# A change to a kernel

A Trainium2 kernel in raw Bass. Each change is traced through the code before it is run; then its result is given, and at the end why.

## The inputs

From the reference program:

~~~python
D_MODEL = 1024
BATCH = 1
SEQ = 512
DEPTH = 2
CHUNK = 64
N_MIXERS = 2
EPS = 1e-6
SSD_EXPAND = 2
SSD_D_INNER = SSD_EXPAND * D_MODEL
SSD_HEAD_DIM = 64
SSD_N_HEADS = SSD_D_INNER // SSD_HEAD_DIM
SSD_N_GROUPS = 8
SSD_HEADS_PER_GROUP = SSD_N_HEADS // SSD_N_GROUPS
SSD_D_STATE = 128
SSD_CONV_W = 4
SSD_BC_DIM = SSD_N_GROUPS * SSD_D_STATE
SSD_CONV_DIM = SSD_D_INNER + 2 * SSD_BC_DIM
SSD_IN_DIM = SSD_D_INNER + SSD_CONV_DIM + SSD_N_HEADS
SC_WIDTH = D_MODEL
SC_CONV_W = 3
FFN_HIDDEN = 2816
FFN_CONV_W = 3
N_SSD_LAYERS = (DEPTH + 1) // 2
N_SC_LAYERS = DEPTH // 2
kernel_name = "hybrid_ssd_shortconv_convffn_sandwich"
_drawn_inputs = setup_inputs
def setup_inputs(seed: int = 0) -> dict:
    key = jax.random.key(seed)
    ks = jax.random.split(key, 20)
    f32 = jnp.float32
    nrm = lambda k, shape, s: jax.random.normal(k, shape, f32) * s
    x = jax.random.normal(ks[0], (BATCH, SEQ, D_MODEL), f32)
    gains = lambda k: 1.0 + nrm(k, (DEPTH, D_MODEL), 0.02)
    dt0 = jnp.exp(jax.random.uniform(ks[8], (N_SSD_LAYERS, SSD_N_HEADS), f32,
                                     np.float32(np.log(1e-3)), np.float32(np.log(1e-1))))
    return {
        "x": x,
        "mix_pre_g": gains(ks[1]),
        "mix_post_g": gains(ks[2]),
        "ffn_pre_g": gains(ks[3]),
        "ffn_post_g": gains(ks[4]),
        "ssd_w_in": nrm(ks[5], (N_SSD_LAYERS, D_MODEL, SSD_IN_DIM), D_MODEL ** -0.5),
        "ssd_conv_w": nrm(ks[6], (N_SSD_LAYERS, SSD_CONV_W, SSD_CONV_DIM), SSD_CONV_W ** -0.5),
        "ssd_conv_b": nrm(ks[7], (N_SSD_LAYERS, SSD_CONV_DIM), 0.01),
        "ssd_dt_bias": dt0 + jnp.log(-jnp.expm1(-dt0)),
        "ssd_A_log": jnp.log(jax.random.uniform(ks[9], (N_SSD_LAYERS, SSD_N_HEADS), f32, 1.0, 16.0)),
        "ssd_D": 1.0 + nrm(ks[10], (N_SSD_LAYERS, SSD_N_HEADS), 0.1),
        "ssd_norm_w": 1.0 + nrm(ks[11], (N_SSD_LAYERS, SSD_D_INNER), 0.02),
        "ssd_w_out": nrm(ks[12], (N_SSD_LAYERS, SSD_D_INNER, D_MODEL), SSD_D_INNER ** -0.5),
        "sc_w_in": nrm(ks[13], (N_SC_LAYERS, D_MODEL, 3 * SC_WIDTH), D_MODEL ** -0.5),
        "sc_conv_w": nrm(ks[14], (N_SC_LAYERS, SC_CONV_W, SC_WIDTH), SC_CONV_W ** -0.5),
        "sc_w_out": nrm(ks[15], (N_SC_LAYERS, SC_WIDTH, D_MODEL), SC_WIDTH ** -0.5),
        "ffn_w_up": nrm(ks[16], (DEPTH, D_MODEL, 2 * FFN_HIDDEN), D_MODEL ** -0.5),
        "ffn_conv_w": nrm(ks[17], (DEPTH, FFN_CONV_W, FFN_HIDDEN), FFN_CONV_W ** -0.5),
        "ffn_conv_b": nrm(ks[18], (DEPTH, FFN_HIDDEN), 0.01),
        "ffn_w_down": nrm(ks[19], (DEPTH, FFN_HIDDEN, D_MODEL), FFN_HIDDEN ** -0.5),
    }
def setup_inputs(seed=0):
    import zlib
    import numpy as np
    out = dict(_drawn_inputs(seed))
    spreads = {}
    factors = {'ffn_post_g': 3.155, 'ssd_conv_b': 3.454, 'ffn_conv_b': 6.286}
    for name, (base, spread) in spreads.items():
        noise = np.random.default_rng([zlib.crc32(name.encode()), seed]).standard_normal(out[name].shape)
        drawn = base * np.exp(spread * noise) if base else spread * noise
        out[name] = __import__('jax').numpy.asarray(drawn.astype(out[name].dtype))
    for name, factor in factors.items():
        out[name] = (out[name] * factor).astype(out[name].dtype)
    return out
~~~

## The kernel

This version passes the check below. Parts that the changes do not touch are left out, as marked.

~~~python
from contextlib import ExitStack, contextmanager
import concourse.bass as bass
from concourse import mybir
F32 = mybir.dt.float32
F32R = mybir.dt.float32r
ALU = mybir.AluOpType
ACT = mybir.ActivationFunctionType
P = 128
EPS = 1e-6
KT = 8
class Tally:
    def __init__(self):
        self.start, self.count, self.per, self.i = 0, 0, 0, None
    def now(self):
        n = self.start + self.count
        return n if self.i is None else self.i * self.per + n
    def up(self, n=1):
        self.count += n
        return self.now()
@contextmanager
def turns(engine, first, end, per):
    for t in per:
        t.start, t.count = t.start + t.count - first * per[t], 0
    with engine.Fori(first, end) as i:
        for t, n in per.items():
            t.i, t.per = i, n
        yield i
        for n, t in enumerate(per):
            assert t.count == t.per, (n, t.count, t.per)
    for t in per:
        t.start, t.count, t.i = t.start + end * t.per, 0, None
def build(nc, x, mix_pre_g, mix_post_g, ffn_pre_g, ffn_post_g, ssd_w_in, ssd_conv_w, ssd_conv_b,
          ssd_dt_bias, ssd_A_log, ssd_D, ssd_norm_w, ssd_w_out, sc_w_in, sc_conv_w, sc_w_out,
          ffn_w_up, ffn_conv_w, ffn_conv_b, ffn_w_down, out):
    _, T, D = x.shape
    C = T // P
    DT = D // P
    DEPTH = mix_pre_g.shape[0]
    INNER = ssd_norm_w.shape[1]
    IT = INNER // P
    HEADS = ssd_D.shape[1]
    GROUPS = 8
    HG = HEADS // GROUPS
    XG = IT // GROUPS
    HX = HG // XG
    HD = P // HX
    STATE = P
    SSD_CW = ssd_conv_w.shape[1]
# ... lines 49 to 51 left out
    HIDDEN = ffn_conv_b.shape[1]
    FT = HIDDEN // P
    CW = ffn_conv_w.shape[1]
    DOWN = [KT, KT, FT - 2 * KT]
# ... lines 56 to 86 left out
    ROWS = [max(at + s.shape[0] for at, s in page) for page in PAGES]
# ... lines 88 to 97 left out
    acs_dram = nc.dram_tensor("acs_dram", [HEADS, T], F32, kind="Internal").ap()
    ctx = ExitStack()
    with ctx:
        def sb(name, shape, dt=F32, stack=ctx):
            return stack.enter_context(nc.sbuf_tensor(name, shape, dt))
        def sem(name):
            return ctx.enter_context(nc.semaphore(name))
        bank = [ctx.enter_context(nc.psum_tensor(f"bank{n}", [P, 512], F32)) for n in range(8)]
        xs = sb("xs", [P, DT, T])
        h_hi, h_lo = sb("h_hi", [P, DT, T], F32R), sb("h_lo", [P, DT, T], F32R)
        w_raw = sb("w_raw", [P, 2, KT, P])
        w_hi, w_lo = sb("w_hi", [P, 2, KT, P], F32R), sb("w_lo", [P, 2, KT, P], F32R)
        ident, ones, tri = sb("ident", [P, P]), sb("ones", [P, P]), sb("tri", [P, P])
        par = sb("par", [P, 4, P])
# ... lines 112 to 117 stand in the diff
            pages = sb("pages", [P, 4, P], stack=start)
        with ExitStack() as ssd:
            y_hi, y_lo = sb("y_hi", [P, IT, T], F32R, ssd), sb("y_lo", [P, IT, T], F32R, ssd)
            acs_tok, dt_tok = sb("acs_tok", [P, C, HEADS], stack=ssd), sb("dt_tok", [P, C, HEADS], stack=ssd)
            d_col = sb("d_col", [P, IT], stack=ssd)
            acs_b = sb("acs_b", [P, HG, T], stack=ssd)
            mask = sb("mask", [P, HG, T], stack=ssd)
            feat = sb("feat", [P, 4, T], stack=ssd)
            pad = sb("pad", [P, 2, SSD_CW - 1 + T], stack=ssd)
            cbm = sb("cbm", [P, T], stack=ssd)
# ... lines 128 to 143 left out
        with ExitStack() as rest:
            hid_hi, hid_lo = sb("hid_hi", [P, FT, T], F32R, rest), sb("hid_lo", [P, FT, T], F32R, rest)
            m = sb("m", [P, DT, T], stack=rest)
            cpad = sb("cpad", [P, CW - 1 + T], stack=rest)
            acc, side, gated = (sb(n, [P, T], stack=rest) for n in ("acc", "side", "gated"))
        with ExitStack() as end:
            out_tok = sb("out_tok", [P, C, D], stack=end)
        x_landed = [sem(f"x_landed{c}") for c in range(C)]
        params_landed, small_landed = sem("params_landed"), sem("small_landed")
        raw_landed = [sem("raw_landed0"), sem("raw_landed1")]
        acs_stored, acs_landed, out_stored = sem("acs_stored"), sem("acs_landed"), sem("out_stored")
        w_hi_done, w_lo_done, unit_done = sem("w_hi_done"), sem("w_lo_done"), sem("unit_done")
        consts_done, x_squared, r_tok_root, r_tok_done = (sem(n) for n in ("consts_done", "x_squared", "r_tok_root", "r_tok_done"))
        xn_ready = sem("xn_ready")
# ... lines 158 to 170 stand in the diff
        out_turned, out_ready = sem("out_turned"), sem("out_ready")
        def one(page_col):
            return par[:, page_col[0], bass.ds(page_col[1], 1)]
        block = ctx.enter_context(nc.Block())
        @block.sync
        def _(sp):
            lo = Tally()
            def load(src, kt=KT, slot=0, free=True):
                n = lo.up()
                if free:
                    sp.wait_ge(w_lo_done, n - 2)
                sp.dma_start(w_raw[:, slot, 0:kt, :], src).then_inc(raw_landed[slot], 16)
            for c in range(C):
                sp.dma_start(x_tok[:, c, :], x[0, c * P:(c + 1) * P, :]).then_inc(x_landed[c], 16)
# ... lines 185 to 231 left out
        def _(pool):
# ... lines 233 to 242 left out
            norms = 0
# ... lines 244 to 255 left out
        def _(act):
            hi, lands, units = Tally(), [Tally(), Tally()], Tally()
            sq, conv, silu, acc_n, gate_n = Tally(), Tally(), Tally(), Tally(), Tally()
            xd, mm_norm, side = Tally(), Tally(), Tally()
            def split(kt=KT):
                slot = hi.count % 2
                n = hi.up()
                act.wait_ge(raw_landed[slot], 16 * lands[slot].up())
                if units.i is not None or units.now() > 0:
                    act.wait_ge(unit_done, units.now())
                nc.scalar.activation(w_hi[:, slot, 0:kt, :], w_raw[:, slot, 0:kt, :], ACT.Copy).then_inc(w_hi_done, 1)
            def unit_ends(kt=KT):
                units.up()
                if kt:
                    split(kt)
                else:
                    act.wait_ge(unit_done, units.now())
            SPLITS = {hi: 1, units: 1, lands[0]: 0.5, lands[1]: 0.5}
            def per(n, **more):
                return {t: int(k * n) for t, k in SPLITS.items()}
# ... lines 276 to 284 stand in the diff
            act.wait_ge(consts_done, 1)
            act.wait_ge(x_squared, C)
            nc.scalar.activation(r_tok[:], sum_sq[:], ACT.Sqrt, bias=eps[:], scale=1.0 / D).then_inc(r_tok_root, 1)
            act.wait_ge(pages_turned, 1)
            for n in range(4):
                last = nc.scalar.copy(par[:, n, 0:ROWS[n]], bank[6][:, n * P:n * P + ROWS[n]])
            last.then_inc(par_done, 1)
# ... lines 292 to 294 left out
            for k in range(DT):
                act.wait_ge(xn_done, k + 1)
                nc.scalar.activation(h_hi[:, k, :], bank[2 + k % 4][:], ACT.Copy, scale=one(col_gain(MIX_PRE, 0, k))).then_inc(h_hi_done, 1)
            split()
            split()
            act.wait_ge(dt_vec, 1)
            nc.scalar.activation(dt_e[:], dt_u[:], ACT.Abs).then_inc(dt_act, 1)
            act.wait_ge(dt_act, 1)
            nc.scalar.activation(dt_e[:], dt_e[:], ACT.Exp, scale=-1.0).then_inc(dt_act, 1)
# ... lines 304 to 316 stand in the diff
                if slot is not None:
                    act.wait_ge(conv_step, conv.now())
                u = mm_of(f)
                nc.scalar.copy(pad[:, f % 2, SSD_CW - 1:], u)
                nc.scalar.activation(feat[:, f, :], u, ACT.Identity, bias=one(col_ssd_b(page_tile)),
                                     scale=one(col_ssd_w(SSD_CW - 1, page_tile))).then_inc(evicted, 1)
# ... lines 323 to 327 left out
            seg, bt, st, ymm, yst = Tally(), Tally(), Tally(), Tally(), Tally()
            exps = Tally()
            exps.up()
            with turns(act, 0, GROUPS, per(6) | {conv: 12, seg: 1, bt: 2, st: 2, yst: 10, sq: 2, exps: EXPS}) as g:
# ... lines 332 to 334 left out
                for j in range(XG):
                    for h in range(HX):
                        rows = slice(h * HD, (h + 1) * HD)
# ... lines 338 to 351 left out
                for j in range(XG):
                    unit_ends()
                    nc.scalar.activation(z_act[:, j, :], bank[j % 2][:], ACT.Silu).then_inc(evicted, 1)
                act.wait_ge(states_mm, st.up())
                nc.scalar.copy(prev[:, 0, :], bank[6][:, 0:HG * HD]).then_inc(prev0_done, 1)
                st.up()
                for j in range(XG):
                    act.wait_ge(y_step, yst.up(4))
                    nc.scalar.activation(y_hi[:, bass.ds(g * XG + j, 1), :], feat[:, 2 + j, :], ACT.Copy,
                                         scale=one(col_norm_w(g * XG + j))).then_inc(y_hi_done, 1)
                    square_of(feat[:, 2 + j, :])
                    yst.up()
            md = Tally()
            def out_proj(o, first):
                for j in range(2):
# ... lines 367 to 373 stand in the diff
            out_proj(0, True)
# ... lines 375 to 381 stand in the diff
                    act.wait_ge(summed, sq.up())
                    nc.scalar.activation(h_hi[:, bass.ds(k, 1), :], xs[:, bass.ds(k, 1), :], ACT.Copy,
                                         scale=one(col_gain(which, layer, k))).then_inc(h_hi_done, 1)
                    nc.scalar.activation(square[:], xs[:, bass.ds(k, 1), :], ACT.Square).then_inc(squared, 1)
            def ffn_up(layer, t, first):
# ... lines 387 to 399 stand in the diff
                for j in range(2):
                    unit_ends(DOWN[2])
                    unit_ends(0 if last and j else DOWN[0])
                    unit_ends(0 if last and j else DOWN[1])
                    nc.scalar.copy(m[:, bass.ds(2 * o + j, 1), :], bank[4 + j][:]).then_inc(m_done, 1)
                    md.up()
                    square_of(bank[4 + j][:])
            for layer in range(DEPTH):
                if layer == 1:
                    boundary(1, MIX_PRE)
# ... lines 410 to 418 stand in the diff
                            unit_ends()
                            conv.up(CW - 1)
                            act.wait_ge(side_step, side.up(3))
                            nc.scalar.activation(hid_hi[:, bass.ds(2 * i + j, 1), :], gated[:], ACT.Copy).then_inc(hid_hi_done, 1)
                    sc_in(0, True)
                    with turns(act, 1, WT // 2, per(6) | {gate_n: 2, conv: 4, side: 6}) as i:
                        sc_in(i, False)
                    sq.up()
                    with turns(act, 0, DT // 4, per(4) | {md: 4, sq: 4}) as i:
                        for j in range(4):
                            unit_ends()
                            nc.scalar.copy(m[:, bass.ds(4 * i + j, 1), :], bank[j][:]).then_inc(m_done, 1)
# ... lines 431 to 433 left out
                ffn_up(layer, 0, True)
                with turns(act, 1, FT // 2, per(4) | {gate_n: 2, conv: 4, side: 4}) as t:
                    ffn_up(layer, t, False)
                sq.up()
                last_turn = 1 if layer == DEPTH - 1 else 0
                with turns(act, 0, DT // 2 - last_turn, per(6) | {md: 2, sq: 2}) as o:
# ... lines 440 to 453 stand in the diff
                dve.wait_ge(w_hi_done, lo.up())
                nc.vector.tensor_tensor(w_lo[:, slot, 0:kt, :], w_raw[:, slot, 0:kt, :],
                                        w_hi[:, slot, 0:kt, :].bitcast(F32), ALU.subtract).then_inc(w_lo_done, 1)
            def unit_ends(kt=KT):
# ... lines 458 to 467 stand in the diff
            for c in range(C):
                nc.vector.tensor_scalar(xn_tok[:, c, :], x_tok[:, c, :], r_tok[:, c:c + 1], None, ALU.mult).then_inc(xn_ready, 1)
            dve.wait_ge(wdt_split, 1)
            nc.vector.tensor_tensor(wdt_lo[:], wdt_raw[:], wdt_hi[:].bitcast(F32), ALU.subtract).then_inc(wdt_split, 1)
            dve.wait_ge(par_done, 1)
            for k in range(DT):
                dve.wait_ge(h_hi_done, hh.up())
                nc.vector.scalar_tensor_tensor(out=h_lo[:, k, :], in0=bank[2 + k % 4][:], scalar=one(col_gain(MIX_PRE, 0, k)),
                                               in1=h_hi[:, k, :].bitcast(F32), op0=ALU.mult, op1=ALU.subtract).then_inc(h_lo_done, 1)
# ... lines 477 to 480 left out
            nc.vector.tensor_tensor(dt_u[:].rearrange(flat, c=C), bank[6][:, 0:C * HEADS].rearrange(flat, c=C),
                                    dt_bias_b[:].unsqueeze(1).to_broadcast([P, C, HEADS]), ALU.add).then_inc(dt_vec, 1)
# ... lines 483 to 486 left out
            nc.vector.scalar_tensor_tensor(out=a_tok[:].rearrange(flat, c=C), in0=dt_tok[:], scalar=-1.0,
                                           in1=a_log_b[:].unsqueeze(1).to_broadcast([P, C, HEADS]),
                                           op0=ALU.mult, op1=ALU.mult).then_inc(dt_vec, 1)
            nc.vector.memset(pad[:, :, 0:SSD_CW - 1], 0.0).then_inc(pads_done, 1)
            dve.wait_ge(small_landed, 64)
            for h in range(HX):
                nc.vector.tensor_copy(d_col[h * HD:(h + 1) * HD, :], d_b[h * HD:(h + 1) * HD, :].rearrange("p (t h) -> p h t", h=HX)[:, h, :])
# ... lines 494 to 500 stand in the diff
            def conv(f, page_tile):
                unit_ends()
                dve.wait_ge(evicted, ev.up())
                for tap in range(SSD_CW - 1):
                    if tap:
                        dve.wait_ge(conv_step, cs.now())
                    nc.vector.scalar_tensor_tensor(out=feat[:, f, :], in0=pad[:, f % 2, tap:tap + T],
                                                   scalar=one(col_ssd_w(tap, page_tile)), in1=feat[:, f, :],
                                                   op0=ALU.mult, op1=ALU.add).then_inc(conv_step, 1)
                    cs.up()
            def by_head(ap):
                return ap.rearrange("p (h e) -> p h e", e=HD)
            with turns(dve, 0, GROUPS, {lo: 6, units: 6, ev: 6, cs: 12, al: 1, sd: 1, ex: EXPS, cb: 1, ms: 2, xt: 2,
                                        st: 2, p0: 1, ss: 4, ym: 2, ys: 10, yh: 2}) as g:
# ... lines 515 to 519 left out
                for h in range(HG):
                    for c in range(C):
                        span = slice(c * P, (c + 1) * P)
                        last = nc.vector.tensor_scalar(mask[:, h, span], acs_b[:, h, span], acs_tok[:, c, bass.ds(g * HG + h, 1)],
# ... lines 524 to 564 left out
                for j in range(XG):
                    dve.wait_ge(y_mm, ym.up())
                    nc.vector.tensor_tensor(e_row[:, j, :], e_row[:, j, :], bank[2 + j][:, P:], ALU.mult).then_inc(y_step, 1)
                    nc.vector.scalar_tensor_tensor(out=feat[:, 2 + j, :], in0=feat[:, 2 + j, :],
                                                   scalar=d_col[:, bass.ds(g * XG + j, 1)], in1=bank[4 + j][:],
                                                   op0=ALU.mult, op1=ALU.add).then_inc(y_step, 1)
                    dve.wait_ge(y_step, ys.up(2))
                    nc.vector.tensor_tensor(feat[:, 2 + j, P:], feat[:, 2 + j, P:], e_row[:, j, :], ALU.add).then_inc(y_step, 1)
                    dve.wait_ge(y_step, ys.up())
                    nc.vector.tensor_tensor(feat[:, 2 + j, :], feat[:, 2 + j, :], z_act[:, j, :], ALU.mult).then_inc(y_step, 1)
                    ys.up()
                    dve.wait_ge(y_hi_done, yh.up())
                    nc.vector.scalar_tensor_tensor(out=y_lo[:, bass.ds(g * XG + j, 1), :], in0=feat[:, 2 + j:3 + j, :],
                                                   scalar=one(col_norm_w(g * XG + j)), in1=y_hi[:, bass.ds(g * XG + j, 1), :].bitcast(F32),
                                                   op0=ALU.mult, op1=ALU.subtract).then_inc(y_step, 1)
                    ys.up()
            def out_proj(o, first):
                for j in range(2):
# ... lines 583 to 589 stand in the diff
                    mdn.up()
            out_proj(0, True)
            with turns(dve, 1, DT // 2, {lo: 4, units: 4, mdn: 2}) as o:
                out_proj(o, False)
# ... lines 594 to 606 stand in the diff
                    nc.vector.scalar_tensor_tensor(out=h_lo[:, bass.ds(k, 1), :], in0=xs[:, bass.ds(k, 1), :],
                                                   scalar=one(col_gain(pre[1], pre[0], k)), in1=h_hi[:, bass.ds(k, 1), :].bitcast(F32),
                                                   op0=ALU.mult, op1=ALU.subtract).then_inc(h_lo_done, 1)
                residual(post[0], post[1], 0)
                with turns(dve, 1, DT, {scaled: 1, xdn: 1, hh: 1}) as k:
# ... lines 612 to 614 left out
            hd, ac, sl, st2 = Tally(), Tally(), Tally(), Tally()
            sl.up(4 * GROUPS)
            def conv_taps(cols):
                dve.wait_ge(acc_done, ac.up())
                for tap in range(CW - 1):
                    if tap:
                        dve.wait_ge(conv_step, cs.now())
                    nc.vector.scalar_tensor_tensor(out=acc[:], in0=cpad[:, tap:tap + T], scalar=one(cols(tap)), in1=acc[:],
                                                   op0=ALU.mult, op1=ALU.add).then_inc(conv_step, 1)
                    cs.up()
            def low_hidden(t):
                dve.wait_ge(hid_hi_done, hd.up())
                nc.vector.tensor_tensor(hid_lo[:, bass.ds(t, 1), :], gated[:].unsqueeze(1), hid_hi[:, bass.ds(t, 1), :].bitcast(F32),
                                        ALU.subtract).then_inc(hid_lo_done, 1)
            def ffn_up(layer, t, first):
# ... lines 630 to 640 stand in the diff
                    dve.wait_ge(silu_done, sl.up())
                    nc.vector.tensor_tensor(gated[:], side[:], acc[:], ALU.mult).then_inc(side_step, 1)
                    st2.up()
                    low_hidden(2 * t + j)
            def sc_in(i, first):
# ... lines 646 to 658 stand in the diff
                    unit_ends()
                    dve.wait_ge(unit_done, units.now())
                    nc.vector.tensor_tensor(side[:], bank[3 * j + 2][:], r_pre[:], ALU.mult).then_inc(side_step, 1)
                    dve.wait_ge(side_step, st2.up())
                    dve.wait_ge(conv_step, cs.now())
                    nc.vector.tensor_tensor(gated[:], side[:], acc[:], ALU.mult).then_inc(side_step, 1)
                    st2.up()
                    low_hidden(2 * i + j)
            for layer in range(DEPTH):
                if layer == 1:
                    boundary((0, FFN_POST), (1, MIX_PRE))
                    sc_in(0, True)
                    with turns(dve, 1, WT // 2, {lo: 6, units: 6, cs: 4, ac: 2, hd: 2, st2: 6}) as i:
                        sc_in(i, False)
# ... lines 673 to 676 left out
                else:
                    nc.vector.memset(cpad[:, 0:CW - 1], 0.0).then_inc(pads_done, 1)
                    dve.wait_ge(pads_done, 2)
                boundary((layer, MIX_POST), (layer, FFN_PRE))
                ffn_up(layer, 0, True)
                with turns(dve, 1, FT // 2, {lo: 4, units: 4, cs: 4, ac: 2, hd: 2, st2: 4, sl: 2}) as t:
                    ffn_up(layer, t, False)
                last_turn = 1 if layer == DEPTH - 1 else 0
                with turns(dve, 0, DT // 2 - last_turn, {lo: 6, units: 6}):
                    for n in range(6):
                        unit_ends(DOWN[(n + 2) % 3])
                if last_turn:
# ... lines 689 to 718 stand in the diff
                last = nc.tensor.transpose(bank[6][:, n * P:n * P + ROWS[n]], pages[0:ROWS[n], n, :], ident[0:ROWS[n], 0:ROWS[n]])
            last.then_inc(pages_turned, 1)
            pe.wait_ge(xn_ready, C)
            for k in range(DT):
                if k >= 4:
                    pe.wait_ge(h_lo_done, k - 3)
# ... lines 725 to 730 stand in the diff
            for c in range(C):
                for k in range(DT):
                    span = slice(c * P, (c + 1) * P)
# ... lines 734 to 762 stand in the diff
                    last = nc.tensor.matmul(bank[2][:, span], feat[:, 0, span], feat[:, 1, span], start=True, stop=True)
                last.then_inc(cb_turned, 1)
                for c in range(C - 1):
                    last = nc.tensor.transpose(bank[3][:, c * P:(c + 1) * P], feat[:, 0, c * P:(c + 1) * P], ident[:])
                last.then_inc(cb_turned, 1)
                group_unit(4)
                for j in range(XG):
                    pe.wait_ge(silu_done, si.up())
                    for c in range(C):
                        last = nc.tensor.transpose(bank[4 + j][:, c * P:(c + 1) * P], feat[:, 2 + j, c * P:(c + 1) * P], ident[:])
                    last.then_inc(x_tok_turned, 1)
                group_unit(5)
                pe.wait_ge(b_tok_done, bt.up())
                pe.wait_ge(xdt_done, xd.up(3))
                for c in range(C - 1):
                    last = nc.tensor.matmul(bank[6 + c // 2][:, c % 2 * HG * HD:(c % 2 + 1) * HG * HD], b_tok[:, c * P:(c + 1) * P],
                                            xdd[:, c, :], start=True, stop=True)
                    if c:
                        last.then_inc(states_mm, 1)
                pe.wait_ge(mask_step, mk.up(2))
                for j in range(XG):
                    for h in range(HX):
                        for c in range(C):
                            cols = slice(j * P + h * HD, j * P + (h + 1) * HD)
                            last = nc.tensor.matmul(bank[4 + j][h * HD:(h + 1) * HD, c * P:(c + 1) * P], xdt[:, c, cols],
                                                    mask[:, j * HX + h, c * P:(c + 1) * P], start=True, stop=True)
                last.then_inc(scan_done, 1)
                pe.wait_ge(prev0_done, bt.now())
                pe.wait_ge(state_step, ss.up(4))
                for j in range(XG):
                    for c in range(1, C):
# ... lines 794 to 846 stand in the diff
                    pe.wait_ge(out_ready, k - 3)
                for c in range(C):
                    last = nc.tensor.transpose(bank[k % 4][:, c * P:(c + 1) * P], xs[:, k, c * P:(c + 1) * P], ident[:])
                last.then_inc(out_turned, 1)
_INS = ["x", "mix_pre_g", "mix_post_g", "ffn_pre_g", "ffn_post_g", "ssd_w_in", "ssd_conv_w", "ssd_conv_b", "ssd_dt_bias",
# ... lines 852 to 867 left out
~~~

## The check

Each version is built for the chip and then run in the instruction-level simulator with its race detector on. The run must end, and the outputs must be finite and agree with the reference within bounds. A version can fail by a data race, a semaphore race, a deadlock, NaN or inf, wrong values, a read of memory that it has not written, or a refusal by the build. The simulator fills memory that was never written with NaN and refuses most reads of bytes that still belong to an earlier tile. The race detector takes semaphore waits and drains, with what follows from them, as order. Queue order serves between TensorE's matmuls and transposes, except in the row-tile case below; on another engine it does not order a compute instruction's write after an earlier compute instruction's read, whatever the distance. It also counts as data races, when nothing orders them, two engines on one PSUM bank and 32-partition quadrant, reads included; two matmuls from different row tiles of one tiling mode into one bank and quadrant; and two Pool instructions in which different Q7 cores both read or both write the same 16 partitions, the cores being counted from each operand's start partition. A wait on an engine's compute instruction covers its earlier compute instructions. Most reads of SBUF or PSUM bytes last written under another tensor's name are refused, padding included.

## Change 1, to the kernel above

~~~diff
--- before.py
+++ after.py
@@ -112,6 +112,7 @@
         eps = sb("eps", [P, 1])
         r_post, r_pre, r_pre2 = sb("r_post", [P, T]), sb("r_pre", [P, T]), sb("r_pre2", [P, T])
         square, total = sb("square", [P, T]), sb("total", [P, T])
+        rms_tok, rms_diag = sb("rms_tok", [P, C]), sb("rms_diag", [P, T])
         with ExitStack() as start:
             x_tok = sb("x_tok", [P, C, D], stack=start)
             xn_tok = sb("xn_tok", [P, C, D], stack=start)
@@ -158,13 +159,14 @@
         xn_done, x_turned, pages_turned, par_done = (sem(n) for n in ("xn_done", "x_turned", "pages_turned", "par_done"))
         dt_mm, dt_act, dt_vec, acs_mm, acs_row_done, acs_tok_done, wdt_split = (
             sem(n) for n in ("dt_mm", "dt_act", "dt_vec", "acs_mm", "acs_row_done", "acs_tok_done", "wdt_split"))
-        h_hi_done, h_lo_done, evicted, pads_done = sem("h_hi_done"), sem("h_lo_done"), sem("evicted"), sem("pads_done")
+        h_hi_done, h_lo_done, evicted, xs_done, pads_done = (sem(n) for n in ("h_hi_done", "h_lo_done", "evicted", "xs_done", "pads_done"))
         seg_done, exps_done, conv_step, silu_done = sem("seg_done"), sem("exps_done"), sem("conv_step"), sem("silu_done")
         cb_turned, b_tok_done, mask_step = sem("cb_turned"), sem("b_tok_done"), sem("mask_step")
         x_tok_turned, xdt_done, states_mm, prev0_done, state_step = (
             sem(n) for n in ("x_tok_turned", "xdt_done", "states_mm", "prev0_done", "state_step"))
         y_mm, y_step, y_hi_done, y_lo_done, scan_done = (sem(n) for n in ("y_mm", "y_step", "y_hi_done", "y_lo_done", "scan_done"))
-        squared, summed, norm_mm, root_done, rstd_done = (sem(n) for n in ("squared", "summed", "norm_mm", "root_done", "rstd_done"))
+        squared, summed, norm_mm, root_done, rstd_step, row_mm, row_done, pre2_done = (
+            sem(n) for n in ("squared", "summed", "norm_mm", "root_done", "rstd_step", "row_mm", "row_done", "pre2_done"))
         m_done, scaled_done, x_done = sem("m_done"), sem("scaled_done"), sem("x_done")
         gate_in, acc_done, side_step, hid_hi_done, hid_lo_done = (
             sem(n) for n in ("gate_in", "acc_done", "side_step", "hid_hi_done", "hid_lo_done"))
@@ -276,9 +278,12 @@
             def square_of(src):
                 act.wait_ge(summed, sq.up())
                 nc.scalar.activation(square[:], src, ACT.Square).then_inc(squared, 1)
-            def root(dst, n):
+            def root(n):
                 act.wait_ge(norm_mm, mm_norm.up())
-                nc.scalar.activation(dst, bank[7][:], ACT.Sqrt, bias=eps[:], scale=1.0 / n).then_inc(root_done, 1)
+                nc.scalar.activation(rms_tok[:], bank[6][:, 0:C], ACT.Sqrt, bias=eps[:], scale=1.0 / n).then_inc(root_done, 1)
+            def keep_row(dst):
+                act.wait_ge(row_mm, mm_norm.now())
+                nc.scalar.copy(dst, bank[7][:]).then_inc(row_done, 1)
             for c in range(C):
                 act.wait_ge(x_landed[c], 16)
                 nc.scalar.activation(xn_tok[:, c, :], x_tok[:, c, :], ACT.Square, accum_out=sum_sq[:, c:c + 1]).then_inc(x_squared, 1)
@@ -304,13 +309,13 @@
             nc.scalar.activation(a_log_b[:], a_log_b[:], ACT.Exp).then_inc(dt_act, 1)
             act.wait_ge(dt_act, 3)
             nc.scalar.activation(dt_e[:], dt_e[:], ACT.Ln, bias=1.0).then_inc(dt_act, 1)
-            for k in range(DT):
-                act.wait_ge(x_turned, k + 1)
-                nc.scalar.copy(xs[:, k, :], bank[k % 2][:]).then_inc(evicted, 1)
             act.wait_ge(acs_mm, 1)
             nc.scalar.copy(acs_row[:], bank[7][0:HEADS, :]).then_inc(acs_row_done, 1)
             act.wait_ge(acs_row_done, 1)
             nc.scalar.copy(decay[:, 0, 0:1], eps[:]).then_inc(exps_done, 1)
+            for k in range(DT):
+                act.wait_ge(x_turned, k + 1)
+                nc.scalar.copy(xs[:, k, :], bank[4 + k % 2][:]).then_inc(xs_done, 1)
             act.wait_ge(pads_done, 1)
             def conv_in(slot, page_tile, f):
                 unit_ends()
@@ -367,7 +372,8 @@
                     unit_ends()
                     unit_ends()
                     if first and j == 0:
-                        root(r_post[:], INNER)
+                        root(INNER)
+                        keep_row(r_post[:])
                     act.wait_ge(m_done, md.up())
                     square_of(m[:, bass.ds(2 * o + j, 1), :])
             sq.up()
@@ -375,7 +381,7 @@
             with turns(act, 1, DT // 2, per(4) | {md: 2, sq: 2}) as o:
                 out_proj(o, False)
             def boundary(layer, which):
-                root(r_post[:], D)
+                root(D)
                 sq.up()
                 with turns(act, 0, DT, {xd: 1, sq: 1}) as k:
                     act.wait_ge(x_done, xd.up())
@@ -387,13 +393,16 @@
                 for j in range(2):
                     unit_ends()
                     if first and j == 0:
-                        root(r_pre[:], D)
+                        unit_ends()
+                        root(D)
+                        keep_row(r_pre[:])
                     act.wait_ge(gate_in, gate_n.up())
                     nc.scalar.activation(acc[:], cpad[:, CW - 1:], ACT.Identity, bias=one(col_ffn_b(layer, 2 * t + j)),
                                          scale=one(col_ffn_w(layer, CW - 1, 2 * t + j))).then_inc(acc_done, 1)
                     act.wait_ge(conv_step, conv.up(CW - 1))
                     nc.scalar.activation(acc[:], acc[:], ACT.Silu).then_inc(silu_done, 1)
-                    unit_ends()
+                    if not (first and j == 0):
+                        unit_ends()
                     act.wait_ge(side_step, side.up(2))
                     nc.scalar.activation(hid_hi[:, bass.ds(2 * t + j, 1), :], gated[:], ACT.Copy).then_inc(hid_hi_done, 1)
             def ffn_down(o, last):
@@ -410,9 +419,10 @@
                     def sc_in(i, first):
                         for j in range(2):
                             unit_ends()
+                            unit_ends()
                             if first and j == 0:
-                                root(r_pre[:], D)
-                            unit_ends()
+                                root(D)
+                                keep_row(r_pre[:])
                             act.wait_ge(gate_in, gate_n.up())
                             nc.scalar.activation(acc[:], cpad[:, CW - 1:], ACT.Copy,
                                                  scale=one(col_sc_w(CW - 1, 2 * i + j))).then_inc(acc_done, 1)
@@ -440,14 +450,14 @@
                     ffn_down(o, False)
                 if last_turn:
                     ffn_down(DT // 2 - 1, True)
-            root(r_post[:], D)
+            root(D)
             for k in range(DT):
                 act.wait_ge(out_turned, k + 1)
                 nc.scalar.copy(out_tok[:, :, k * P:(k + 1) * P], bank[k % 4][:].rearrange("p (c l) -> p c l", l=P)).then_inc(out_ready, 1)
         @block.vector
         def _(dve):
             lo, units = Tally(), Tally()
-            ev, cs, hh, xdn, roots, rstd = Tally(), Tally(), Tally(), Tally(), Tally(), Tally()
+            ev, cs, hh, xdn, roots, rs, rows = (Tally() for _ in range(7))
             scaled, mdn = Tally(), Tally()
             def split(kt=KT):
                 slot = lo.count % 2
@@ -458,10 +468,17 @@
                 units.up()
                 if kt:
                     split(kt)
-            def rstd_of(row):
+            def rstd(kept):
                 dve.wait_ge(root_done, roots.up())
-                nc.vector.reciprocal(row, row).then_inc(rstd_done, 1)
-                dve.wait_ge(rstd_done, rstd.up())
+                nc.vector.reciprocal(rms_tok[:], rms_tok[:]).then_inc(rstd_step, 1)
+                dve.wait_ge(rstd_step, rs.up())
+                nc.vector.tensor_tensor(rms_diag[:].rearrange("p (c l) -> p c l", l=P), ident[:].unsqueeze(1).to_broadcast([P, C, P]),
+                                        rms_tok[:].unsqueeze(2).to_broadcast([P, C, P]), ALU.mult).then_inc(rstd_step, 1)
+                rs.up()
+                if kept:
+                    dve.wait_ge(row_done, rows.up())
+                else:
+                    dve.wait_ge(row_mm, roots.now())
             dve.wait_ge(r_tok_root, 1)
             nc.vector.reciprocal(r_tok[:], r_tok[:]).then_inc(r_tok_done, 1)
             dve.wait_ge(r_tok_done, 1)
@@ -494,7 +511,6 @@
             dve.wait_ge(acs_mm, 2)
             nc.vector.tensor_copy(acs_tok[:].rearrange("p c h -> p (c h)"), bank[6][:, 0:C * HEADS]).then_inc(acs_tok_done, 1)
             dve.wait_ge(acs_tok_done, 1)
-            ev.up(DT)
             al, sd, ex, cb, ms, xt, st, p0, ss, ym, ys, yh = (Tally() for _ in range(12))
             ex.up()
             sd.up()
@@ -583,7 +599,7 @@
                     unit_ends()
                     unit_ends()
                     if first and j == 0:
-                        rstd_of(r_post[:])
+                        rstd(True)
                     dve.wait_ge(unit_done, units.now())
                     nc.vector.tensor_tensor(m[:, bass.ds(2 * o + j, 1), :], bank[j][:].unsqueeze(1), r_post[:].unsqueeze(1),
                                             ALU.mult).then_inc(m_done, 1)
@@ -594,13 +610,13 @@
             def residual(layer, which, k):
                 if xdn.i is not None:
                     dve.wait_ge(x_done, xdn.now())
-                nc.vector.tensor_tensor(side[:].unsqueeze(1), m[:, bass.ds(k, 1), :], r_post[:].unsqueeze(1), ALU.mult).then_inc(scaled_done, 1)
+                nc.vector.tensor_tensor(side[:].unsqueeze(1), m[:, bass.ds(k, 1), :], bank[7][:].unsqueeze(1), ALU.mult).then_inc(scaled_done, 1)
                 dve.wait_ge(scaled_done, scaled.up())
                 nc.vector.scalar_tensor_tensor(out=xs[:, bass.ds(k, 1), :], in0=side[:].unsqueeze(1), scalar=one(col_gain(which, layer, k)),
                                                in1=xs[:, bass.ds(k, 1), :], op0=ALU.mult, op1=ALU.add).then_inc(x_done, 1)
                 xdn.up()
             def boundary(post, pre):
-                rstd_of(r_post[:])
+                rstd(False)
                 dve.wait_ge(m_done, mdn.now())
                 def low(k):
                     dve.wait_ge(h_hi_done, hh.up())
@@ -630,11 +646,13 @@
                 for j in range(2):
                     unit_ends()
                     if first and j == 0:
-                        rstd_of(r_pre[:])
+                        unit_ends()
+                        rstd(True)
                     dve.wait_ge(unit_done, units.now())
                     nc.vector.tensor_tensor(cpad[:, CW - 1:], bank[2 * j][:], r_pre[:], ALU.mult).then_inc(gate_in, 1)
                     conv_taps(lambda tap: col_ffn_w(layer, tap, 2 * t + j))
-                    unit_ends()
+                    if not (first and j == 0):
+                        unit_ends()
                     dve.wait_ge(unit_done, units.now())
                     nc.vector.tensor_tensor(side[:], bank[2 * j + 1][:], r_pre[:], ALU.mult).then_inc(side_step, 1)
                     dve.wait_ge(side_step, st2.up())
@@ -646,13 +664,15 @@
                 for j in range(2):
                     unit_ends()
                     if first and j == 0:
-                        rstd_of(r_pre[:])
-                        nc.vector.tensor_tensor(r_pre2[:], r_pre[:], r_pre[:], ALU.mult).then_inc(rstd_done, 1)
-                        dve.wait_ge(rstd_done, rstd.up())
+                        unit_ends()
+                        rstd(True)
+                        nc.vector.tensor_tensor(r_pre2[:], r_pre[:], r_pre[:], ALU.mult).then_inc(pre2_done, 1)
+                        dve.wait_ge(pre2_done, 1)
                     dve.wait_ge(unit_done, units.now())
                     nc.vector.tensor_tensor(side[:], bank[3 * j][:], r_pre2[:], ALU.mult).then_inc(side_step, 1)
                     dve.wait_ge(side_step, st2.up())
-                    unit_ends()
+                    if not (first and j == 0):
+                        unit_ends()
                     dve.wait_ge(unit_done, units.now())
                     nc.vector.tensor_tensor(cpad[:, CW - 1:], side[:], bank[3 * j + 1][:], ALU.mult).then_inc(gate_in, 1)
                     conv_taps(lambda tap: col_sc_w(tap, 2 * i + j))
@@ -689,30 +709,43 @@
                     for n in range(6):
                         unit_ends(DOWN[(n + 2) % 3] if n < 4 else 0)
                 mdn.up(DT)
-            rstd_of(r_post[:])
+            rstd(False)
             dve.wait_ge(m_done, mdn.now())
             residual(1, FFN_POST, 0)
             with turns(dve, 1, DT, {scaled: 1, xdn: 1}) as k:
                 residual(1, FFN_POST, k)
         @block.tensor
         def _(pe):
-            lo, sm, hl, norms, xdn = Tally(), Tally(), Tally(), Tally(), Tally()
+            lo, sm, hl, rs, hd = Tally(), Tally(), Tally(), Tally(), Tally()
             def three(dst, wh, wl, xh, xl, start, stop):
                 nc.tensor.matmul(dst, wh, xh, start=start, stop=False)
                 nc.tensor.matmul(dst, wl, xh, start=False, stop=False)
                 return nc.tensor.matmul(dst, wh, xl, start=False, stop=stop)
-            def unit(dst, in_hi, in_lo, kt=KT, k0=0, start=True, stop=True, by_tile=False):
+            def unit(dst, in_hi, in_lo, kt=KT, k0=0, start=True, stop=True, by_tile=None):
                 slot = lo.count % 2
                 pe.wait_ge(w_lo_done, lo.up())
                 for k in range(kt):
                     if by_tile:
-                        pe.wait_ge(h_lo_done, hl.up())
+                        pe.wait_ge(by_tile[0], by_tile[1] + k + 1)
                     last = three(dst, w_hi[:, slot, k, :], w_lo[:, slot, k, :], in_hi[:, k0 + k, :], in_lo[:, k0 + k, :],
                                  start and k == 0, stop and k == kt - 1)
                 last.then_inc(unit_done, 1)
-            def norm(tiles):
+            def two_units(dst0, dst1):
+                pe.wait_ge(w_lo_done, lo.up(2))
+                for k in range(KT):
+                    pe.wait_ge(h_lo_done, hl.up())
+                    for slot, dst in enumerate((dst0, dst1)):
+                        last = three(dst, w_hi[:, slot, k, :], w_lo[:, slot, k, :], h_hi[:, k, :], h_lo[:, k, :], k == 0, k == KT - 1)
+                        if k == KT - 1:
+                            last.then_inc(unit_done, 1)
+            def norm_sum(tiles):
                 pe.wait_ge(summed, sm.up(tiles + 1))
-                nc.tensor.matmul(bank[7][:], ones[:], total[:], start=True, stop=True).then_inc(norm_mm, 1)
+                for c in range(C):
+                    last = nc.tensor.matmul(bank[6][:, c:c + 1], total[:, c * P:(c + 1) * P], ones[:, 0:1], start=True, stop=True)
+                last.then_inc(norm_mm, 1)
+            def norm_row():
+                pe.wait_ge(rstd_step, rs.up(2))
+                nc.tensor.matmul(bank[7][:], ones[:], rms_diag[:], start=True, stop=True).then_inc(row_mm, 1)
             pe.wait_ge(consts_done, 4)
             pe.wait_ge(params_landed, 16 * N_PARAM)
             for n in range(4):
@@ -725,6 +758,12 @@
                 for c in range(C):
                     last = nc.tensor.transpose(bank[2 + k % 4][:, c * P:(c + 1) * P], xn_tok[:, c, k * P:(k + 1) * P], ident[:])
                 last.then_inc(xn_done, 1)
+            ev, si, bt, mk, xd, ss = (Tally() for _ in range(6))
+            def group_unit(n):
+                ev.up()
+                if ev.i is not None or ev.now() > 2:
+                    pe.wait_ge(evicted, ev.now() - 2)
+                unit(bank[n % 2][:], h_hi, h_lo)
             pe.wait_ge(par_done, 1)
             pe.wait_ge(wdt_split, 2)
             pe.wait_ge(h_lo_done, hl.up(DT))
@@ -734,29 +773,25 @@
                     last = three(bank[6][:, c * HEADS:(c + 1) * HEADS], h_hi[:, k, span], h_lo[:, k, span], wdt_hi[:, k, :],
                                  wdt_lo[:, k, :], k == 0, k == DT - 1)
             last.then_inc(dt_mm, 1)
-            for k in range(DT):
-                if k >= 2:
-                    pe.wait_ge(evicted, k - 1)
-                for c in range(C):
-                    last = nc.tensor.transpose(bank[k % 2][:, c * P:(c + 1) * P], x_tok[:, c, k * P:(k + 1) * P], ident[:])
-                last.then_inc(x_turned, 1)
+            group_unit(0)
             pe.wait_ge(dt_vec, 3)
             for c in range(C):
                 last = nc.tensor.matmul(bank[7][0:HEADS, c * P:(c + 1) * P], a_tok[:, c * HEADS:(c + 1) * HEADS], tri[:],
                                         start=True, stop=True)
             last.then_inc(acs_mm, 1)
             nc.tensor.matmul(bank[6][:, 0:C * HEADS], tri[:], a_tok[:], start=True, stop=True).then_inc(acs_mm, 1)
-            pe.wait_ge(acs_tok_done, 1)
+            group_unit(1)
+            for k in range(DT):
+                if k >= 2:
+                    pe.wait_ge(xs_done, k - 1)
+                for c in range(C):
+                    last = nc.tensor.transpose(bank[4 + k % 2][:, c * P:(c + 1) * P], x_tok[:, c, k * P:(k + 1) * P], ident[:])
+                last.then_inc(x_turned, 1)
             pe.wait_ge(acs_row_done, 1)
             nc.tensor.transpose(bank[7][:, 0:P], ident[:], ident[:]).then_inc(scan_done, 1)
-            ev, si, bt, mk, xd, ss, ys = (Tally() for _ in range(7))
-            ev.up(DT)
-            def group_unit(n):
-                pe.wait_ge(evicted, ev.up() - 2)
-                unit(bank[n % 2][:], h_hi, h_lo)
-            with turns(pe, 0, GROUPS, {lo: 6, ev: 6, si: 4, bt: 1, mk: 2, xd: 3, ss: 4}) as g:
-                for n in range(4):
-                    group_unit(n)
+            def group(last_group):
+                group_unit(2)
+                group_unit(3)
                 pe.wait_ge(silu_done, si.up(2))
                 for c in range(C):
                     span = slice(c * P, (c + 1) * P)
@@ -794,53 +829,67 @@
                         last = nc.tensor.matmul(bank[2 + j][:, c * P:(c + 1) * P], prev[:, c - 1, j * P:(j + 1) * P],
                                                 feat[:, 1, c * P:(c + 1) * P], start=True, stop=True)
                     last.then_inc(y_mm, 1)
+                if not last_group:
+                    group_unit(0)
+                    group_unit(1)
+            with turns(pe, 0, GROUPS - 1, {lo: 6, ev: 6, si: 4, bt: 1, mk: 2, xd: 3, ss: 4}):
+                group(False)
+            group(True)
             def out_proj(first):
                 for j in range(2):
+                    if first and j == 0:
+                        pe.wait_ge(y_step, 5 * KT)
                     unit(bank[j][:], y_hi, y_lo, stop=False)
+                    if first and j == 0:
+                        pe.wait_ge(y_step, 5 * IT)
+                    if first and j == 1:
+                        norm_row()
                     unit(bank[j][:], y_hi, y_lo, k0=KT, start=False)
                     if first and j == 0:
-                        norm(IT)
+                        norm_sum(IT)
             pe.wait_ge(evicted, ev.now())
-            pe.wait_ge(y_step, 10 * GROUPS)
             out_proj(True)
             with turns(pe, 1, DT // 2, {lo: 4}):
                 out_proj(False)
-            def ffn_up(first):
+            def up_proj(banks, first):
+                if first:
+                    two_units(bank[0][:], bank[1][:])
+                    norm_sum(DT)
+                    unit(bank[2][:], h_hi, h_lo)
+                    norm_row()
+                for n in range(3 if first else 0, banks):
+                    unit(bank[n][:], h_hi, h_lo)
+            def down_proj(first):
                 for j in range(2):
-                    unit(bank[2 * j][:], h_hi, h_lo, by_tile=first and j == 0)
-                    if first and j == 0:
-                        norm(DT)
-                    unit(bank[2 * j + 1][:], h_hi, h_lo)
-            def sc_in(first):
-                for j in range(2):
-                    unit(bank[3 * j][:], h_hi, h_lo, by_tile=first and j == 0)
-                    if first and j == 0:
-                        norm(DT)
-                    unit(bank[3 * j + 1][:], h_hi, h_lo)
-                    unit(bank[3 * j + 2][:], h_hi, h_lo)
+                    for n, kt in enumerate(DOWN):
+                        if first and j == 0:
+                            pe.wait_ge(hid_lo_done, hidden - FT + n * KT + kt)
+                        unit(bank[4 + j][:], hid_hi, hid_lo, kt=kt, k0=n * KT, start=n == 0, stop=n == 2)
             hidden = 0
             for layer in range(DEPTH):
-                norm(DT)
+                norm_sum(DT)
+                norm_row()
                 if layer == 1:
-                    sc_in(True)
+                    up_proj(6, True)
                     with turns(pe, 1, WT // 2, {lo: 6}):
-                        sc_in(False)
+                        up_proj(6, False)
+                    for n in range(4):
+                        unit(bank[n][:], hid_hi, hid_lo, by_tile=None if n else (hid_lo_done, hidden))
+                    with turns(pe, 1, DT // 4, {lo: 4}):
+                        for n in range(4):
+                            unit(bank[n][:], hid_hi, hid_lo)
                     hidden += WT
-                    pe.wait_ge(hid_lo_done, hidden)
-                    with turns(pe, 0, DT // 4, {lo: 4}):
-                        for j in range(4):
-                            unit(bank[j][:], hid_hi, hid_lo)
-                    norm(DT)
-                ffn_up(True)
+                    norm_sum(DT)
+                    norm_row()
+                up_proj(4, True)
                 with turns(pe, 1, FT // 2, {lo: 4}):
-                    ffn_up(False)
+                    up_proj(4, False)
                 hidden += FT
-                pe.wait_ge(hid_lo_done, hidden)
-                with turns(pe, 0, DT // 2, {lo: 6}):
-                    for j in range(2):
-                        for n, kt in enumerate(DOWN):
-                            unit(bank[4 + j][:], hid_hi, hid_lo, kt=kt, k0=n * KT, start=n == 0, stop=n == 2)
-            norm(DT)
+                down_proj(True)
+                with turns(pe, 1, DT // 2, {lo: 6}):
+                    down_proj(False)
+            norm_sum(DT)
+            norm_row()
             for k in range(DT):
                 pe.wait_ge(x_done, 3 * DT + k + 1)
                 if k >= 4:
~~~

### Trace

1. Hunks in order.
- SBUF adds `rms_tok` [P,4] and `rms_diag` [P,512].
- Semaphores `xs_done`, `rstd_step`, `row_mm`, `row_done`, `pre2_done` come in; `rstd_done` goes.
- ACT: `root` writes `rms_tok` from bank 6 columns 0:4; `keep_row` copies bank 7 into `r_post`/`r_pre`; the xs copies move later, to banks 4/5.
- ACT and DVE: the second `unit_ends` moves forward in the first `ffn_up`/`sc_in` tile.
- DVE: `rstd_of` becomes `rstd(kept)`; `residual` reads bank 7; `ev.up(DT)` goes.
- PE: `two_units`, `norm_sum` (bank 6), `norm_row` (bank 7), group units rotated by two, finer waits before `out_proj`, down and sc-out, and the waits `acs_tok_done` and `y_step, 10 * GROUPS` removed.

2. Norm arithmetic. `norm_sum` uses lhsT `total[:, c*P:(c+1)*P]` and rhs `ones[:, 0:1]`, so bank6[m,c] = sum over k of total[k, cP+m]. DVE forms diag[k, cP+l] = ident[k,l]·rms[k,c]. `ones` as lhsT then gives rms[l,c] in every row of bank 7, the old broadcast row. Four `start=True` matmuls share bank 6; the Trainium skill says `first_mm` clears bits and not data, and none of them accumulates. Closed.

3. Operands. Root reads PSUM and writes SBUF. `residual` has one PSUM input (bank 7), within the one-PSUM-tensor rule. The broadcasts are [P,4,128] on both sides. `rms_tok` is written by ACT before DVE reads it, and `rms_diag` by DVE before PE reads it. Legal.

4. Norm semaphores. Per norm, `norm_mm` rises by 1, `root_done` by 1, `rstd_step` by 2 and `row_mm` by 1. DVE waits `rs.up()` = 1, 3, 5, ...; PE waits `rs.up(2)` = 2, 4, 6, .... `keep_row` waits `mm_norm.now()`, the norm's index, and DVE's `roots.now()` is the same index. `row_done` counts only kept norms (out_proj, ffn 0, sc, ffn 1), matching the four `rstd(True)` calls. None of these runs inside a `turns`. Consistent.

5. Can the new tiles be overwritten early? ACT's next `rms_tok` write waits `norm_mm`, and PE had already waited `rstd_step` in the previous `norm_row`. DVE rewrites `rms_diag` after `row_mm` or `row_done`, so after PE's read. The next bank 7 write waits a later `rstd_step`, which covers DVE's residual reads; ACT's `keep_row` read is covered because DVE waits `row_done`. The next bank 6 write waits `summed`, fed by ACT squares after root. For the first norm, `y_step` 80 is past the DVE state reads and, through `y_hi_done`, ACT's `prev` copy. Closed.

6. Prologue. Does `group_unit(0)` before `acs_mm` deadlock against DVE? It needs `w_lo_done` 1. DVE's first two splits must precede `conv`, whose own `unit_ends` loads the third. DVE's old lines 494 to 500 hold none, so they lie in left-out code before DVE's `acs_mm` wait; the exact line is unseen. Both left-out spans there precede the `a_tok` write, so neither sits behind `acs_mm`. ACT's two `split()` calls precede its dt work. No cycle is visible.

7. xs move. Transposes k=0,1 write banks 4,5, last used by xn tiles 2,3,6,7; PE has waited `h_lo_done` 8, and DVE's h_lo follows ACT's h_hi. For k=2, PE waits `xs_done` 1; for k=7, 6. Does the later `x_tok` read meet ssd tiles at the same bytes? `x_tok` and `xn_tok` take 32 KiB, exactly under `y_hi`, whose first write on ACT follows its wait for `x_turned` 8. Bank 4/5 reuse in group 0 follows `silu_done`, later than the xs copies on ACT. Closed.

8. Removed `acs_tok_done` wait. The next bank 6 write is the states matmul after `xdt_done`, a DVE increment later than the `acs_tok` copy. Bank 7 keeps `acs_row_done`. Closed.

9. Group counts. Before the loop `ev`=2 and `lo`=2. In turn 0 `group_unit(2)` makes `ev` 3 and waits 1; in turn 3 it makes 21 and waits 19; after 7 turns `ev`=44 and the last group ends at 48. ACT raises `evicted` six per group: 48. DVE dropped its offset of 8 in step. Each turn has six units, so the assertions hold and slot parity stays even. Units 0 and 1 of the next group still follow `y_mm`, so the PE sequence inside the loop is only rotated and ACT's rewrites of feat keep their order.

10. `out_proj`. Each head tile raises `y_step` 5 times, so 40 covers y tiles 0 to 7, just what the first unit reads, and 80 covers all. `evicted` 48 frees banks 0/1. PE then does units 49, 50, `norm_sum`, unit 51, `norm_row`, unit 52. ACT splits weights 51, 52 before root, and DVE does the same before `rstd`. No cycle.

11. `two_units`. `lo` is even, so slots 0/1 are correct. `hl` continues 9, 10, ..., 16. The two open groups are in different banks. ACT's rewrite of slot 0 waits that slot's own last matmul through `unit_done`. PE's third unit needs `w_lo` 3, which DVE makes before `rstd`; `norm_row` follows. With the second `unit_ends` moved, first calls still make 4 (ffn) or 6 (sc). Bank 0 is rewritten by unit 5 in ffn, needing DVE's third `unit_ends`, after its reads of banks 0/1; the sc spacing works likewise. Closed.

12. sc-out starts after `hid_lo_done` 23, while DVE may still be in the last sc turn. Is bank 0 still being read? The unit is the 25th since sc began and needs the w_lo made by DVE's 23rd `unit_ends`, at i=3, j=1, after bank 0's last read at i=3, j=0. Its k waits run 23 to 30, so banks 1 to 3 come after everything. Closed.

13. `down_proj`. Layer 0 waits 8, 16, 22; layer 1 has `hidden` 52 and waits 38, 46, 52. Each equals the tiles the unit reads; hid_hi is covered because DVE waits `hid_hi_done`. Banks 4/5 were freed by the earlier boundary. The final norm leaves bank 7 for the last residuals, and `x_done` 25 to 32 matches.

14. Space. Growth is about 2 KiB. In the `rest` phase: 49152+24576+1536+2048+6144+4096+2064 = 89616 plus 114696 = 204312 and small padding, below about 208 KiB. The `ssd` phase has left-out tiles, so its total cannot be formed; this stays open.

15. Weighing. The riskiest access is sc-out's early write of bank 0, closed by `pe.wait_ge(w_lo_done, lo.up())`. Next is DVE reading bank 7, closed by `pe.wait_ge(rstd_step, rs.up(2))`. No printed line leads to a fault; what remains is the unseen ssd space and the unseen split lines. The forecast is that the version passes.

Verdict before the run: it passes the check (chance of passing: 83 in 100).

### Result

The version passed the check.

## Why change 1 passed

A near version failed with a data race:

~~~text
RaceCondition: Single-core race (core 0)
READ(rms_diag) without proper synchronization with prior op WRITE(rms_diag) which is DVE instruction #829, but this READ is only synchronized with DVE instructions through #828.
Prior Instruction I-2687 : DVE TensorTensor wait:S[rstd_step]>=12 out=[dt.float32@rms_diag_set:[[512, 128], [1, 512]]] in=[dt.float32@ident_set:[[128, 128], [0, 4], [1, 128]], dt.float32@rms_tok_set:[[4, 128], [1, 4], [0, 128]]] op=AluOpType.mult  update:S[rstd_step]++1
[cut]
~~~

From that version to this one:

~~~diff
--- before.py
+++ after.py
@@ -166,6 +166,6 @@
             sem(n) for n in ("x_tok_turned", "xdt_done", "states_mm", "prev0_done", "state_step"))
         y_mm, y_step, y_hi_done, y_lo_done, scan_done = (sem(n) for n in ("y_mm", "y_step", "y_hi_done", "y_lo_done", "scan_done"))
-        squared, summed, norm_mm, root_done, rstd_step, row_mm, row_done = (
-            sem(n) for n in ("squared", "summed", "norm_mm", "root_done", "rstd_step", "row_mm", "row_done"))
+        squared, summed, norm_mm, root_done, rstd_step, row_mm, row_done, pre2_done = (
+            sem(n) for n in ("squared", "summed", "norm_mm", "root_done", "rstd_step", "row_mm", "row_done", "pre2_done"))
         m_done, scaled_done, x_done = sem("m_done"), sem("scaled_done"), sem("x_done")
         gate_in, acc_done, side_step, hid_hi_done, hid_lo_done = (
@@ -667,6 +667,6 @@
                         unit_ends()
                         rstd(True)
-                        nc.vector.tensor_tensor(r_pre2[:], r_pre[:], r_pre[:], ALU.mult).then_inc(rstd_step, 1)
-                        dve.wait_ge(rstd_step, rs.up())
+                        nc.vector.tensor_tensor(r_pre2[:], r_pre[:], r_pre[:], ALU.mult).then_inc(pre2_done, 1)
+                        dve.wait_ge(pre2_done, 1)
                     dve.wait_ge(unit_done, units.now())
                     nc.vector.tensor_tensor(side[:], bank[3 * j][:], r_pre2[:], ALU.mult).then_inc(side_step, 1)
@@ -874,6 +874,9 @@
                     with turns(pe, 1, WT // 2, {lo: 6}):
                         up_proj(6, False)
-                    for i in range(DT):
-                        unit(bank[i % 4][:], hid_hi, hid_lo, by_tile=(hid_lo_done, hidden) if i == 0 else None)
+                    for n in range(4):
+                        unit(bank[n][:], hid_hi, hid_lo, by_tile=None if n else (hid_lo_done, hidden))
+                    with turns(pe, 1, DT // 4, {lo: 4}):
+                        for n in range(4):
+                            unit(bank[n][:], hid_hi, hid_lo)
                     hidden += WT
                     norm_sum(DT)
~~~

The easiest place to break was the count shared through `rstd_step`. PE waits for two increments per norm with `pe.wait_ge(rstd_step, rs.up(2))`: the reciprocal, then the multiply that writes `rms_diag`. This holds only while DVE raises that semaphore exactly twice per norm.

The near version raised it a third time in the `sc_in` norm, on the `r_pre2` multiply. Five norms gave 10 and `r_pre2` made 11. At the sixth norm, the boundary after `sc_in`, the reciprocal made 12, which is PE's sixth wait; the `rms_diag` write would make 13. The message fits: the unsynchronised write, I-2687, itself waits for `S[rstd_step]>=12`, and the read is ordered only through DVE instruction #828, likely the reciprocal. The read is likely the `norm_row` matmul, since the message does not print it.

The passing version sends that increment to its own semaphore: `.then_inc(pre2_done, 1)` with `dve.wait_ge(pre2_done, 1)`, executed once. Then norm six ends at 12, and PE's wait covers the `rms_diag` write. The count comes from the code; the missing order comes from the message. The stale read on a chip is not run.

The trace in hindsight. The forecast was right. Step 4 decided it: two `rstd_step` increments per norm against PE waits 2, 4, 6, which over eight norms end at 16. It gave the right count but did not trace the `r_pre2` multiply; `pre2_done` appears only in step 1.



Step 6 rested on unseen split lines, step 8 on the unprinted line that raises `xdt_done`, and step 9 partly on left-out `evicted` calls. The pass settles, for the check, that the prologue does not deadlock and that the ssd space left open in step 14 fits.

To carry over. When one engine's semaphore is waited on by a fixed stride per round, check that every round raises it exactly that often, including a round with one extra instruction such as the `r_pre2` multiply.
